# A change to a kernel

A Trainium2 kernel in raw Bass. Each change is traced through the code before it is run; then its result is given, and at the end why.

## The inputs

From the reference program:

~~~python
D_MODEL = 1024
BATCH = 1
SEQ = 256
DEPTH = 2
N_EVEN = (DEPTH + 1) // 2
N_ODD = DEPTH // 2
MLSTM_HEADS = 4
MLSTM_HEAD_DIM = 128
MLSTM_W = MLSTM_HEADS * MLSTM_HEAD_DIM
MLSTM_CHUNK = 128
CONV_K = 4
NSA_HEADS = 8
NSA_GROUPS = 2
NSA_HPG = NSA_HEADS // NSA_GROUPS
NSA_HEAD_DIM = 64
NSA_W = NSA_HEADS * NSA_HEAD_DIM
NSA_KV_W = NSA_GROUPS * NSA_HEAD_DIM
CMP_LEN = 32
CMP_STRIDE = 16
CMP_HIDDEN = 128
SEL_BLOCK = 64
SEL_TOPK = 16
WINDOW = 512
Q_BLOCK = 128
ROPE_THETA = 500000.0
ROPE_DIM = NSA_HEAD_DIM // 4
EVEN_MIX_W = MLSTM_W + NSA_W
MLSTM_SPLITS = (MLSTM_W,) * 5 + (MLSTM_HEADS, MLSTM_HEADS)
NSA_SPLITS = (NSA_W,) + (NSA_KV_W,) * 6 + (3 * NSA_HEADS, NSA_W)
MLSTM_COLS = sum(MLSTM_SPLITS)
NSA_COLS = sum(NSA_SPLITS)
EVEN_IN_COLS = MLSTM_COLS + NSA_COLS
HGRN_HEADS = 8
HGRN_HEAD_DIM = 128
HGRN_W = HGRN_HEADS * HGRN_HEAD_DIM
HGRN_CHUNK = 64
ODD_IN_COLS = 4 * HGRN_W
EPS = 1e-6
NEG = -1e30
DEPTH_2 = 1
N_META = 16
BLOCK = 128
HEAD_DIM = 64
D_FF = 2816
def setup_inputs(seed=0):
    out = dict(first_inputs(seed))
    for name, value in second_inputs(seed + 1).items():
        if name != "x":
            out[name + "_2"] = value
    return out
def setup_inputs(seed=0):
    import zlib
    import numpy as np
    out = dict(_drawn_inputs(seed))
    spreads = {}
    factors = {'mlstm_conv_b': 8.0,
     'mlstm_head_norm': 8.0,
     'nsa_q_norm': 8.0,
     'nsa_k_norm': 8.0,
     'cmp_k_pos': 8.0,
     'cmp_v_pos': 3.322,
     'hgrn_head_norm': 4.989,
     'ffn1_norm_2': 7.26,
     'mix_norm_2': 4.452,
     'rwkv_w_up_2': 4.806,
     'rwkv_k_k_2': 200.0,
     'rwkv_k_a_2': 3.846,
     'rwkv_lnx_w_2': 195.586,
     'rwkv_lnx_b_2': 194.794,
     'ffn2_norm_2': 27.916,
     'final_norm_2': 22.902}
    for name, (base, spread) in spreads.items():
        noise = np.random.default_rng([zlib.crc32(name.encode()), seed]).standard_normal(out[name].shape)
        drawn = base * np.exp(spread * noise) if base else spread * noise
        out[name] = __import__('jax').numpy.asarray(drawn.astype(out[name].dtype))
    for name, factor in factors.items():
        out[name] = (out[name] * factor).astype(out[name].dtype)
    return out
~~~

## The kernel

This version passes the check below. Parts that the changes do not touch are left out, as marked.

~~~python
from contextlib import ExitStack
import numpy as np
import concourse.bass as bass
from concourse import mybir
F32 = mybir.dt.float32
F32R = mybir.dt.float32r
BF16 = mybir.dt.bfloat16
U32 = mybir.dt.uint32
ALU = mybir.AluOpType
ACT = mybir.ActivationFunctionType
AX = mybir.AxisListType
P = 128
# ... lines 13 to 16 left out
TT = T + TM
# ... lines 18 to 20 left out
NCMP = 15
# ... lines 22 to 33 left out
GU_UNITS = 2 * FT
DN_UNITS = FT
P_UNITS = 26
# ... lines 37 to 44 left out
U_PO = U_P + P_UNITS
U_F2 = U_PO + KT
N_UNITS = U_F2 + GU_UNITS + DN_UNITS
E_KC, E_NQK, E_VSW, E_QK, E_V, E_SMALL, E_OZ, E_NZ = 0, 2, 8, 10, 18, 22, 23, 31
E_OWNER = "a" * 8 + "vv" + "a" * 8 + "vvvv" + "a" * 13
H_F, H_Q, H_Z0, H_IV, H_Z1 = 0, 8, 16, 17, 25
H_OWNER = "a" * 17 + "v" * 8 + "a" * 7
# ... lines 52 to 58 stand in the diff
G_H = G_EO + KT
G_HO = G_H + H_UNITS
G_F1 = G_HO + KT
G_P = G_F1 + GU_UNITS + KT
G_PO = G_P + P_UNITS
# ... lines 64 to 69 left out
def drained(owner, g):
    return OWNER[:g + 1].count(owner)
# ... lines 72 to 74 left out
    at, out = 0, {}
# ... lines 76 to 79 left out
VEC, NVEC = _offsets([
    ("norm0", 8), ("norm1", 8), ("ffn1", 8), ("mix", 8), ("ffn2", 8), ("final", 8),
    ("ev_b", 35), ("conv_w", 32), ("conv_b", 8), ("mnorm", 4), ("nqk", 6), ("kcn", 1),
    ("fp_b", 8), ("qp_b", 8), ("z_b", 8), ("lb0", 8), ("lb1", 8), ("hnorm", 8),
    ("mu", 14), ("nmu", 14), ("w0", 4), ("a0", 4), ("k_k", 4), ("k_a", 4), ("r_k", 4), ("lnx_w", 4), ("lnx_b", 4),
# ... lines 85 to 87 left out
CST, NCST = _offsets([
    ("ident", 128), ("ones", 128), ("blk", 128), ("nge", 128),
    ("nones", 128), ("rwmask", 192), ("rwtail", 192), ("rlev", 6 * 64), ("rlevt", 64), ("istack", 64),
# ... lines 91 to 93 left out
def constants():
# ... lines 95 to 100 left out
    put("ones", np.ones((P, P)))
    put("blk", (row // 64 == col // 64) * 1.0)
    put("nge", (row >= col) * -1.0)
    put("nones", -np.ones((P, P)))
    put("le", (row <= col) * 1.0)
    put("gt", (row > col) * 1.0)
    def rope(pos):
# ... lines 108 to 110 left out
        cos, sin = np.ones((P, len(pos))), np.zeros((P, len(pos)))
# ... lines 112 to 151 left out
def pack(i):
# ... lines 153 to 166 left out
    at = [0]
# ... lines 168 to 189 left out
    rows = np.concatenate([r(512)] + [512 + pair[j] for j in range(4)])
    units(f["ev_w_out"][0][rows])
    od = f["od_w_in"][0]
    for lo, hi in ((0, D), (2 * D, 3 * D), (3 * D, 3 * D + P), (D, 2 * D), (3 * D + P, 4 * D)):
# ... lines 194 to 284 left out
def program(nc, stream, vec_d, row_d, mat_d, cst_d, x_d, out_d):
    with ExitStack() as ctx:
# ... lines 287 to 289 left out
        def S(name):
            for engine, names in ONCE.items():
                if name in names:
                    name = engine + "_once"
            if name not in sems:
                sems[name] = ctx.enter_context(nc.semaphore(name))
            return sems[name]
# ... lines 297 to 307 left out
        mixT = sb("mixT", [P, KT, TT])
# ... lines 309 to 311 left out
        cst = sb("cst", [P, CST1])
        eps = sb("eps", [P, 4])
        ident_bf = sb("ident_bf", [P, P], BF16)
        later_bf = sb("later_bf", [P, P], BF16)
        before_bf = sb("before_bf", [P, P], BF16)
        notyet_bf = sb("notyet_bf", [P, P], BF16)
        rstd = sb("rstd", [P, TT])
        ps = ctx.enter_context(nc.psum_tensor("ps", [P, 8, 512], F32))
# ... lines 320 to 392 left out
        AR = hT[:].rearrange("p (m w) t -> p m w t", w=2)
        BK = sq[:].rearrange("p (m w) t -> p m w t", w=2)
# ... lines 395 to 397 left out
        sbq = sb("sbq", [P, 4, TT], at=att)
        sbk = sb("sbk", [P, 4, 3 * P], at=att)
        sbv = sb("sbv", [P, 4, 3 * P], at=att)
        sbvt = sb("sbvt", [P, 3, 512], at=att)
        zl = sb("zl", [P, 2, 432], at=att)
        zp = sb("zp", [P, 2, 432], at=att)
        zA = sb("zA", [P, 2, 432], at=att)
# ... lines 405 to 420 left out
        tailA = tail[:, 0:128].rearrange("p (w t) -> p w t", w=2)
        tailB = tail[:, 128:256].rearrange("p (w t) -> p w t", w=2)
# ... lines 423 to 426 left out
        def C(name, n=P, rows=P):
            at = CST[name]
            return cst[0:rows, at:at + n] if at < CST1 else cst1[0:rows, at - CST1:at - CST1 + n]
# ... lines 430 to 435 left out
            def step(ins, sem=own):
                key = next((e for e, names in ONCE.items() if sem in names), sem)
                n[key] = n.get(key, 0) + 1
                assert key == sem or once(sem)[1] == n[key], sem
                ins.then_inc(S(sem), 1)
                eng.wait_ge(S(sem), n[key])
# ... lines 442 to 444 left out
        def _(sp):
            sp.dma_start(xT[:], x_d).then_inc(S("x_in"), 16)
            sp.dma_start(vec[:], vec_d).then_inc(S("early_in"), 16)
            sp.dma_start(cst[:, 0:2 * P], cst_d[:, 0:2 * P]).then_inc(S("early_in"), 16)
# ... lines 449 to 451 left out
            sp.dma_start(cst[:, 2 * P:], cst_d[:, 2 * P:CST1]).then_inc(S("consts_in"), 16)
# ... lines 453 to 466 left out
        def _(pool):
# ... lines 468 to 490 left out
                else:
                    nc.gpsimd.tensor_tensor(d[:, :, 0:b], cv[:, :, 0:b], cv[:, :, b - 1:b].broadcast_to([P, n, b]),
                                            ALU.subtract).then_inc(S("lev_d"), 1)
                    nc.gpsimd.tensor_copy(d[:, :, b:], cv[:, :, b:]).then_inc(S("lev_d"), 1)
# ... lines 495 to 501 stand in the diff
                    if li == 0:
                        pool.wait_ge(S("r_n0"), 2)
                        pool.wait_ge(S("r_n0t"), 1)
                    if li >= 2:
# ... lines 506 to 521 left out
        def _(pe):
            def mm(out, lhsT, rhs, start=True, stop=True):
                return nc.tensor.matmul(out, lhsT, rhs, start=start, stop=stop, skip_group_check=True)
# ... lines 525 to 531 left out
            def bank(g):
                if g >= MM_BANKS:
                    who = OWNER[g - MM_BANKS]
                    pe.wait_ge(S("drained_" + who), drained(who, g - MM_BANKS))
# ... lines 536 to 552 left out
            def token_pair(u, g, ready):
# ... lines 554 to 556 left out
                wh, wl = [w[:, u % SLOTS:u % SLOTS + 2, :] for w in (whi, wlo)]
                for tt in range(2):
                    for k in range(KT):
                        pe.wait_ge(S(ready[0]), ready[1] + k + 1)
                        tok, at = slice(TM + tt * P, TM + tt * P + P), slice(k * P, (k + 1) * P)
# ... lines 562 to 575 stand in the diff
                           24: second_layer, 26: kc_ss, 28: kc_rot, 30: forget_sums, 32: gate_rows}
                feature_pair(U_E, G_E, TM, ready)
                for j in range(2, E_UNITS):
                    if j in (E_VSW, E_V, E_V + 2):
# ... lines 580 to 611 left out
            def transposed():
                pe.wait_ge(S("drained_a"), drained("a", G_E + E_SMALL))
# ... lines 614 to 634 left out
            def forget_sums():
# ... lines 636 to 638 left out
                mm(ps[:, 4, 4:8], C("ones"), gl[:, 3, 0:4], False, True).then_inc(S("bcum"), 1)
# ... lines 640 to 646 left out
            def mlstm():
# ... lines 648 to 650 left out
                pe.wait_ge(S("drained_a"), drained("a", G_EO - 1))
                def front(h):
# ... lines 653 to 657 left out
                    mm(ps[:, b + 1, 0:P], ident_bf[:], before_bf[:], False, True)
                    mm(ps[:, b + 1, T:T + P], one, rows4[:, 2, P:T], True, False)
                    mm(ps[:, b + 1, T:T + P], ident_bf[:], before_bf[:], False, True)
# ... lines 661 to 663 left out
                def back(h):
# ... lines 665 to 669 left out
                    for out, l0, l1 in ((0, vtok[:, 0, h * P:(h + 1) * P], vtok[:, 1, h * P:(h + 1) * P]),
                                        (T, C("ones"), C("ones"))):
# ... lines 672 to 679 left out
            def attention():
# ... lines 681 to 688 left out
                def scores(n):
                    qt, g = n // 2, n % 2
                    nk = P * (qt + 1)
                    for i in range(4):
# ... lines 693 to 695 left out
                        for kind in range(2):
                            o = kind * T
                            mm(ps[:, i, o:o + nk], q, nqk[64 * g:64 * g + 64, 4 + kind, 0:nk], True, False)
                            m = mm(ps[:, i, o + nk - P:o + nk], ident_bf[:], later_bf[:], False, True)
# ... lines 700 to 732 left out
                for n in range(5):
                    if n < 4:
                        scores(n)
                    if n == 0:
                        pe.wait_ge(*once("mh_sq"))
                        for j in range(2):
                            m = mm(ps[:, 4 + j, :], C("ones"), rs[:, 2 * j:2 * j + 2, :].rearrange("p a b -> p (a b)"))
# ... lines 740 to 756 left out
            def hgrn():
                for lev in range(9):
                    q = qkl[:, lev % 2, :].rearrange("p (h t w) -> p h t w", h=8, t=2)
                    pe.wait_ge(S("lev_qk"), 2 * lev + 2)
                    if lev < 8:
                        b0 = 4 * ((lev + 1) % 2)
                        if lev == 1:
                            pe.wait_ge(S("drained_a"), drained("a", G_HO - 1))
                            pe.wait_ge(S("drained_v"), drained("v", G_HO - 1))
# ... lines 766 to 790 left out
                for j in range(4):
                    if j % 2 == 0:
                        pe.wait_ge(*once(("hg_sq", "hg_sq2")[j // 2]))
                    m = mm(ps[:, j, :], C("ones"), dif[:, 0, j * 512:(j + 1) * 512])
# ... lines 795 to 797 left out
            def ffn(tag, u0, g0, first):
                d0 = drained("v", g0 - 1)
                def gate_up(it, f4):
                    for j in range(2 * f4, 2 * f4 + 2):
                        pe.wait_ge(S("w_split"), it * 8 + (u0 + j + 1))
                        pe.wait_ge(S("drained_v"), it * 8 + (d0 + j - 3))
                        s = (u0 + j) % SLOTS
                        for k in range(KT):
                            at = slice(k * P, (k + 1) * P)
# ... lines 807 to 817 left out
                for m in range(KT):
                    b = bank(g0 + GU_UNITS + m)
                    for k in range(FT):
# ... lines 821 to 826 left out
                        last = mm3(ps[:, b, 0:TT], wh[:, n % KT, :], wl[:, n % KT, :], fH[:, k, :], fL[:, k, :],
                                   k == 0, k == FT - 1)
                        if n % KT == KT - 1:
                            last.then_inc(S("w_used"), 1)
            def mixer_in():
                between = {3: decay_rates, 5: learning_rates, 8: key_lengths}
                feature_pair(U_P, G_P, 0, ("norm_h", 3 * KT))
                for j in range(2, P_UNITS):
                    feature_tile(U_P + j, G_P + j, 0, ("norm_h", 3 * KT))
                    if j in between:
# ... lines 837 to 848 stand in the diff
                    m = mm(ps[:, 4 + j, 0:TT], mat[0:32, MAT["wup"] + j * P:MAT["wup"] + (j + 1) * P], pr[0:32, 12, 1:1 + TT])
                m.then_inc(S("lora_w"), 1)
            def learning_rates():
                pe.wait_ge(*once("decay_th"))
                for j in range(4):
                    m = mm(ps[:, 4 + j, 0:TT], mat[32:64, MAT["wup"] + j * P:MAT["wup"] + (j + 1) * P], pr[32:64, 12, 1:1 + TT])
                m.then_inc(S("lora_a"), 1)
            def key_lengths():
                pe.wait_ge(*once("a_th"))
                pe.wait_ge(*once("kk_sq"))
# ... lines 859 to 878 stand in the diff
                    pe.wait_ge(S("sb_v"), j)
# ... lines 880 to 906 stand in the diff
                    return AR[halves[a], j, w, 64 * c:64 * c + 64]
                def bk(a, j, c, w):
                    return BK[halves[a], j, w, 64 * c:64 * c + 64]
                for p in range(2):
# ... lines 911 to 916 left out
                pe.wait_ge(S("r_tail"), 2)
                for a in range(2):
                    mm(ps[halves[a], 4, 256:320], tailA[halves[a], 0, :], tailB[halves[a], 0, :])
                    for w in range(2):
                        m = mm(ps[halves[a], 4, w * 128:w * 128 + 128], tailB[halves[a], w, :],
                               tailA[halves[a], :, :].rearrange("p w t -> p (w t)"))
                m.then_inc(S("r_mats"), 1)
                for i, (p, a) in enumerate(((0, 0), (0, 1), (1, 0), (1, 1))):
                    b = (0, 2, 4, 0)[i]
                    if i >= 2:
                        pe.wait_ge(S("r_mask"), i - 1)
                    for j in whole:
                        for w in range(2):
                            for e in range(2):
                                c, at = 2 * p + e, (j % 2) * 256 + w * 128
                                m = mm(ps[halves[e], b + j // 2, at:at + 128].rearrange("p (w t) -> p w t", w=2), bk(a, j, c, w),
                                       AR[halves[a], j, :, 64 * c:64 * c + 64])
# ... lines 934 to 938 left out
                def alpha(p):
                    return lambda j: AR[:, j, 0, p * P:(p + 1) * P]
                def value(p):
                    return lambda j: pr[:, 8 + j, 1 + p * P:1 + (p + 1) * P]
                def key(p, w):
                    return lambda j: BK[:, j, w, p * P:(p + 1) * P]
                pe.wait_ge(S("r_mask"), 3)
                turned(3, alpha(0)).then_inc(S("r_tok"), 1)
                pe.wait_ge(S("r_mask"), 4)
                turned(5, value(0)).then_inc(S("r_tok"), 1)
                turned(4, alpha(1)).then_inc(S("r_tok"), 1)
                pe.wait_ge(S("r_n0"), 2)
                turned(6, value(1)).then_inc(S("r_tok"), 1)
                for a in range(2):
                    mm(ps[halves[a], 7, 0:64], tailA[halves[a], 0, :], C("istack", 64)[halves[a], :])
# ... lines 954 to 1007 left out
                for c in range(4):
# ... lines 1009 to 1013 left out
                    for j in whole:
                        for a in range(2):
                            hh, h = slice((2 * j + a) * 64, (2 * j + a) * 64 + 64), 8 * p + 2 * j + a
# ... lines 1017 to 1107 left out
        def _(act):
            step, act_n = in_order(act, "act_step")
            def func(out, in_, f, sem="act_step", **kw):
                step(nc.scalar.activation(out, in_, f, **kw), sem)
# ... lines 1112 to 1157 left out
            def high(v, it=0):
                act.wait_ge(S(f"w_ready{v % SLOTS}"), it * (8 // SLOTS * 16) + 16 * (v // SLOTS + 1))
                nc.scalar.activation(whi[:, v % SLOTS, :], ring[:, v % SLOTS, :], ACT.Copy).then_inc(S("w_high"), 1)
# ... lines 1161 to 1163 left out
            before_norm = {"norm1": ("drained_v", drained("v", G_EO - 1)), "ffn1": ("drained_v", drained("v", G_HO - 1)),
                           "mix": ("drained_v", drained("v", G_F1 + GU_UNITS - 1)), "ffn2": ("drained_v", drained("v", G_PO - 1)),
                           "final": ("drained_v", drained("v", G_F2 + GU_UNITS - 1))}
            def drain(g, out, width=T, bias=None, rows=P):
                act.wait_ge(S("w_used"), used_by(g))
                kw = {"bias": bias} if bias is not None else {}
                func(out, ps[0:rows, g % MM_BANKS, 0:width], ACT.Identity, "drained_a", **kw)
            def even_in():
# ... lines 1172 to 1181 left out
                for j in range(E_UNITS):
                    if E_OWNER[j] == "a":
                        drain(G_E + j, dst[j], bias=V("ev_b", j))
# ... lines 1185 to 1221 left out
            def mlstm():
# ... lines 1223 to 1226 left out
                for h in range(5):
                    if h < 4:
# ... lines 1229 to 1234 left out
                        func(mE[:, h % 2, T:T + P], ps[:, b + 1, T:T + P], ACT.Exp, "mlstm_e", scale=-1.0,
                             bias=gl[:, 5, 4 + h:5 + h])
# ... lines 1237 to 1246 left out
            def attention():
                act.wait_ge(*once("cmp_sub"))
                func(pc[:], pc[:], ACT.Exp, "cmp_e")
                turn = [0]
                for n in range(5):
                    if n < 4:
                        qt = n // 2
                        nk = P * (qt + 1)
                        for i in range(4):
# ... lines 1256 to 1258 left out
                            for kind in range(2):
                                func(prob[:, n % 2, i, kind * T:kind * T + nk], ps[:, i, kind * T:kind * T + nk], ACT.Exp, "att_exp",
                                     bias=pst[:, n % 2, i, kind:kind + 1], accum_out=pst[:, n % 2, i, 2 + kind:3 + kind])
                    if n == 0:
                        heads()
                    if n >= 1:
                        for j in range(1 + 2 * ((n - 1) // 2 + 1)):
# ... lines 1266 to 1268 left out
                            rows = NCMP if j == 0 else P
                            func(pt[0:rows, t % 2, :], ps[0:rows, 4 + t % 2, :], ACT.Copy, "att_pt")
                mix_high("mix_x", 0, range(4, KT), TM)
            def hgrn_in():
                act.wait_ge(*once("lb_arg"))
                func(lbs[:, 0, :], lbs[:, 0, :], ACT.Tanh, "lb_th", scale=0.5)
                for j in range(H_UNITS):
                    if H_OWNER[j] == "a":
                        dst, bias, m = ((fF, "fp_b", j), (fQ, "qp_b", j - H_Q), (fZ, "z_b", j - H_Z0 - (8 if j > H_Z0 else 0)))[min(j // 8, 2)]
                        drain(G_H + j, dst[:, m, :], bias=V(bias, m))
                    ahead(U_H + j)
                    if H_OWNER[j] == "a":
                        if j == 7:
                            func(dif[:, 1, :].rearrange("p (a b) -> p a b", a=8), fF[:], ACT.Tanh, "f_th", scale=0.5)
                            act.wait_ge(S("f_ready"), 8)
                            func(fF[:], fF[:], ACT.Ln, "f_log")
                        if j == 15:
                            act.wait_ge(*once("f_read"))
                            func(dif[:, 1, :].rearrange("p (a b) -> p a b", a=8), fQ[:], ACT.Tanh, "q_th", scale=0.5)
                        if j == H_UNITS - 2:
                            powers((0,))
            def powers(levels):
                for lev in levels:
# ... lines 1292 to 1294 left out
                    func(d[:, :, 0:b], d[:, :, 0:b], ACT.Exp, "lev_e", scale=-1.0)
                    func(d[:, :, b:], d[:, :, b:], ACT.Exp, "lev_e")
            def hgrn():
                powers(range(1, 8))
                act.wait_ge(S("lev_s"), 4 * 8)
                func(qkl[:, 1, :].rearrange("p (a b) -> p a b", a=8), fZ, ACT.Tanh, "z_th", scale=0.5)
# ... lines 1301 to 1305 left out
                for i in range(2):
                    act.wait_ge(*once(("hg_ss", "hg_ss2")[i]))
                    r = dif[:, 1, i * 1024:(i + 1) * 1024]
                    func(r, ps[:, 2 * i:2 * i + 2, :].rearrange("p a b -> p (a b)"), ACT.Ln, scale=1.0 / P, bias=eps[:, 0:1])
                    func(r, r, ACT.Exp, ("hg_rs", "hg_rs2")[i], scale=-0.5)
                mix_high("mix_x", 4, range(KT), TM)
            def ffn(u0, g0, first):
                d0 = drained("v", g0 - 1)
                def gate(it, f4):
                    act.wait_ge(S("w_used"), it * 8 + (u0 + 2 * f4 + 1))
                    act.wait_ge(S("drained_v"), it * 8 + (d0 + 2 * f4 + 1 - 8))
                    nc.scalar.activation(fth[:, f4, :], ps[:, (g0 + 2 * f4) % MM_BANKS, 0:TT], ACT.Tanh,
                                         scale=0.5).then_inc(S("ffn_th"), 1)
# ... lines 1319 to 1326 left out
            def mixer_in():
                def lora():
                    act.wait_ge(S("drained_v"), drained("v", G_P + 1))
                    func(pr[0:32, 12, 1:1 + TT], pr[0:32, 12, 1:1 + TT], ACT.Tanh, "lora_th")
                    func(pr[:, 13, 1:1 + TT], pr[:, 13, 1:1 + TT], ACT.Tanh, "g_th", scale=0.5)
                def decay_rates():
                    act.wait_ge(*once("lora_w"))
                    for j in range(4):
                        func(pD[:, j, :], ps[:, 4 + j, 0:TT], ACT.Tanh, "decay_th" if j == 3 else "act_step", scale=0.5, bias=V("w0", j))
                def learning_rates():
                    act.wait_ge(*once("lora_a"))
                    for j in range(4):
                        func(pA[:, j, :], ps[:, 4 + j, 0:TT], ACT.Tanh, "a_th" if j == 3 else "act_step", scale=0.5, bias=V("a0", j))
# ... lines 1340 to 1343 left out
                def key_lengths():
                    act.wait_ge(*once("kk_n2"))
                    func(pT[:], pT[:], ACT.Ln, scale=2.0 ** 20)
                    func(pT[:], pT[:], ACT.Exp, "kk_rs", scale=-0.5, bias=eps[:, 3:4])
                def decay_products():
                    act.wait_ge(*once("cum"))
                    func(pT[:], pC[:], ACT.Exp, "e_c")
                def decay_quotients():
                    act.wait_ge(*once("cum_x"))
                    func(pD[:], pD[:], ACT.Exp, "e_cx")
                def decay_inverses():
                    func(pC[:], pC[:], ACT.Exp, "e_nc", scale=-1.0)
                between = {2: lora, 3: decay_rates, 5: learning_rates, 7: key_squares, 9: key_lengths,
                           14: decay_products, 15: decay_quotients, 17: decay_inverses}
                stick = {"q": sbq, "k": sbk, "v": sbv}
                n_shift = 0
                for j in range(P_UNITS):
                    act.wait_ge(S("w_used"), used_by(G_P + j))
                    now = ps[:, (G_P + j) % MM_BANKS, 0:TT]
                    if P_RWKV[j] is None:
                        kind, m = P_STICK[j]
                        func(stick[kind][:, m, 0:TT], now, ACT.Copy, "drained_a", scale=0.125 if kind == "q" else 1.0)
                    else:
                        if n_shift == 0:
                            act.wait_ge(S("sb_pad"), 3)
                        if n_shift >= 4:
                            before = [g for g in range(j) if P_RWKV[g] is not None][n_shift - 4]
                            act.wait_ge(S("drained_v"), drained("v", G_P + before))
# ... lines 1372 to 1401 stand in the diff
                pair = lambda p: slice(8 * p, 8 * p + 8)
                by_head = lambda b: ps[:, b, :].rearrange("p (h j) -> p h j", j=64)
                for p in range(2):
                    act.wait_ge(S("r_ab"), 2)
                    func(rN0[:, pair(p), :], ps[:, 6:8, p * 256:(p + 1) * 256].rearrange("p a (j t) -> p a j t", j=4), ACT.Copy, "r_n0")
                for i, (out, b) in enumerate(((rWA[:, pair(0), 64:128], 3), (tokv[:, pair(0), :], 5),
                                              (rWA[:, pair(1), 64:128], 4), (tokv[:, pair(1), :], 6))):
                    act.wait_ge(S("r_tok"), i + 1)
                    func(out, by_head(b), ACT.Copy, "r_tokc")
                act.wait_ge(S("r_tok"), 5)
                func(rWA[:, 16, 64:128], ps[:, 7, 0:64], ACT.Copy)
                func(tokv[:, 16, :], ps[:, 7, 64:128], ACT.Copy, "r_tokc")
                for g, b in ((0, 3), (1, 4)):
                    act.wait_ge(S("r_w"), g + 1)
                    func(rWA[:, pair(g), 0:64], by_head(b), ACT.Copy, "r_wc")
                act.wait_ge(S("r_w"), 3)
                func(rWA[:, 16, 0:64], ps[:, 5, 0:64], ACT.Copy, "r_wc")
                for li, b in enumerate(RW_LEVELS):
                    for g in groups_at(b):
                        q0, n = RW_GROUPS[g]
                        act.wait_ge(S("r_x"), level_count(li, g))
                        func(rX[:, q0:q0 + n, :], ps[:, (0, 1, 7)[g], 0:64 * n].rearrange("p (q t) -> p q t", q=n), ACT.Copy, "r_xc")
                for g, b in ((0, 0), (1, 4)):
                    act.wait_ge(S("r_u"), g + 1)
                    func(rUM[:, pair(g), :].rearrange("p (b h) t -> p b h t", b=2),
                         ps[:, b:b + 2, :].rearrange("p b (h t) -> p b h t", h=4), ACT.Copy, "r_uc")
                act.wait_ge(S("r_u"), 3)
                func(rUM[:, 16, :], ps[:, 7, 0:P], ACT.Copy, "r_uc")
                for p in range(2):
                    act.wait_ge(S("r_r"), p + 1)
                    for e in range(2):
                        at = 128 * p + 64 * e
                        func(yT[:, :, at:at + 64], ps[:, 4 * p + e, 256:512].rearrange("p (j t) -> p j t", j=4), ACT.Copy,
                             "r_y0c" if e else "act_step")
                act.wait_ge(S("r_r"), 3)
                func(yT[:, :, 256:TT], ps[:, 0, 64:128].rearrange("p (j t) -> p j t", j=4), ACT.Copy, "r_y0c")
# ... lines 1438 to 1441 left out
                func(pT[:], ps[:, 0:4, 0:TT], ACT.Ln, scale=1.0 / 64, bias=eps[:, 1:2])
                func(pT[:], pT[:], ACT.Exp, "gn_rs", scale=-0.5)
# ... lines 1444 to 1458 left out
            squares_behind("final", U_F2 + GU_UNITS, DN_UNITS, G_F2 + GU_UNITS, 0, TT)
        @block.vector
        def _(dve):
# ... lines 1462 to 1469 left out
            def stt(out, a, s, b, op0, op1, sem="dve_step"):
                step(nc.vector.scalar_tensor_tensor(out=out, in0=a, scalar=s, in1=b, op0=op0, op1=op1), sem)
# ... lines 1472 to 1474 left out
            def norm(tag, c0, n, w):
# ... lines 1476 to 1482 left out
                split = tag != "final"
# ... lines 1484 to 1494 left out
            def mix_low(n, k, c0):
                dve.wait_ge(S("mix_hi"), n)
                tt(aL[:, k, c0:TT], mixT[:, k, c0:TT], aH[:, k, c0:TT].bitcast(F32), ALU.subtract, "mix_split")
            def mix_split(k, c0):
                step(nc.vector.tensor_copy(aH[:, k, c0:TT], mixT[:, k, c0:TT]))
                tt(aL[:, k, c0:TT], mixT[:, k, c0:TT], aH[:, k, c0:TT].bitcast(F32), ALU.subtract, "mix_split")
            def setup():
                for j, v in enumerate((EPS, LNX_EPS, 1.0, 10 * float(np.log(2.0)))):
                    step(nc.vector.memset(eps[:, j:j + 1], v), "setup")
                step(nc.vector.memset(qkpre[:, :, 0:3], 0.0), "setup")
            def masks():
                dve.wait_ge(S("consts_in"), 64)
                step(nc.vector.tensor_copy(ident_bf[:], C("ident")), "setup")
                ts(before_bf[:], C("gt"), BIG, None, ALU.mult, sem="setup")
                ts(notyet_bf[:], C("nge"), BIG, None, ALU.mult, sem="setup")
                ts(later_bf[:], C("nge"), 1.0, -BIG, ALU.add, ALU.mult, sem="setup")
# ... lines 1511 to 1515 left out
            def drain_pair(g, outs, off):
                dve.wait_ge(S("w_used"), used_by(g + 1))
                for j, out in enumerate(outs):
                    src = ps[:, (g + 1) % MM_BANKS, :].rearrange("p (t u n) -> p t u n", t=2, u=2)[:, :, j, :]
                    tt(out, src, mid(row[:, off + j * P:off + (j + 1) * P], 2), ALU.add, "drained_v")
            def convolved(j):
                dve.wait_ge(S("drained_a"), drained("a", G_E + E_QK + j))
# ... lines 1523 to 1621 left out
            def attention():
# ... lines 1623 to 1641 left out
                for n in range(5):
# ... lines 1643 to 1658 left out
                    if n >= 1:
                        qt, g = (n - 1) // 2, (n - 1) % 2
                        dve.wait_ge(S("att_av"), n)
                        rows = slice(64 * g, 64 * g + 64)
# ... lines 1663 to 1670 left out
            def residual(tag, g0, c0, scale=1.0):
                for m in range(KT):
# ... lines 1673 to 1675 left out
                    stt(xT[:, m, c0:TT], ps[:, (g0 + m) % MM_BANKS, 0:TT - c0], scale, xT[:, m, c0:TT], ALU.mult, ALU.add, "drained_v")
            def hgrn_in():
# ... lines 1678 to 1698 left out
                stt(fQ[:], t8, 1.0, fQ[:], ALU.add, ALU.mult, "q_ready")
# ... lines 1700 to 1703 left out
            def hgrn():
# ... lines 1705 to 1734 left out
                stt(fZ, qkl[:, 1, :].rearrange("p (a b) -> p a b", a=8), 1.0, fZ, ALU.add, ALU.mult)
                for h in range(KT + 1):
                    at = slice(h * T, (h + 1) * T)
                    if h in (0, 4):
                        dve.wait_ge(*once(("hg_rs", "hg_rs2")[h // 4]))
                        half = slice(h * T, (h + 4) * T)
                        tt(dif[:, 1, half], dif[:, 1, half], ps[:, 4 + h // 2:6 + h // 2, :].rearrange("p a b -> p (a b)"), ALU.mult)
                    if h < KT:
                        stt(mixT[:, h, TM:TT], dif[:, 1, at], V("hnorm", h), fZ[:, h, :], ALU.mult, ALU.mult, "mix_x")
                    if h >= 1:
                        mix_low(4 + h, h - 1, TM)
            def ffn(u0, g0, first):
                d0 = drained("v", g0 - 1)
                def pair(it, f4, f):
                    half, prod = fhalf[:], fact[:, f4 % 2, :]
                    dve.wait_ge(S("ffn_th"), it * 4 + (first + f4 + 1))
                    dve.wait_ge(S("drained_v"), it * 8 + (d0 + 2 * f4))
                    nc.vector.scalar_tensor_tensor(out=half, in0=fth[:, f4, :], scalar=1.0,
                                                   in1=ps[:, (g0 + 2 * f4) % MM_BANKS, 0:TT], op0=ALU.add,
                                                   op1=ALU.mult).then_inc(S("drained_v"), 1)
                    dve.wait_ge(S("drained_v"), it * 8 + (d0 + 2 * f4 + 1))
                    dve.wait_ge(S("w_used"), it * 8 + (u0 + 2 * f4 + 2))
                    nc.vector.tensor_tensor(prod, half, ps[:, (g0 + 2 * f4 + 1) % MM_BANKS, 0:TT],
                                            ALU.mult).then_inc(S("drained_v"), 1)
                    dve.wait_ge(S("drained_v"), it * 8 + (d0 + 2 * f4 + 2))
# ... lines 1760 to 1769 left out
                dve.wait_ge(S("drained_v"), d0 + GU_UNITS)
                dve_n["drained_v"] += GU_UNITS
                residual("mix" if first == 0 else "final", g0 + GU_UNITS, 0, 0.25)
            def mixer_in():
# ... lines 1774 to 1792 left out
                def scaled_keys():
                    stt(k, pT[:], 1.0, k, ALU.add, ALU.mult)
                    tt(pA[:], pA[:], pK[:], ALU.mult)
                def cumulative():
# ... lines 1797 to 1799 left out
                def exclusive():
                    tt(pD[:], pC[:], pD[:], ALU.subtract, "cum_x")
                def rho():
                    dve.wait_ge(*once("e_c"))
                    step(nc.vector.tensor_copy(eL[:, :, 0:4], pT[:, :, RW_CHUNK - 1:4 * RW_CHUNK:RW_CHUNK]))
                    tt(AR[:, :, 1, :], pr[:, 0:4, 1:1 + TT], pT[:], ALU.mult)
                def alpha():
                    dve.wait_ge(*once("e_cx"))
                    stt(AR[:, :, 0, :], pK[:], -1.0, pD[:], ALU.mult, ALU.mult)
                def beta():
                    dve.wait_ge(*once("e_nc"))
# ... lines 1811 to 1818 stand in the diff
                n_shift = 0
                for j in range(P_UNITS):
                    i = P_RWKV[j]
                    if i is not None:
                        dve.wait_ge(S("shift"), n_shift + 1)
                        stt(pr[:, i, 1:1 + TT], ps[:, (G_P + j) % MM_BANKS, 0:TT], V("nmu", i), pS[:, n_shift % 4, 0:TT],
                            ALU.mult, ALU.add, "drained_v")
                        n_shift += 1
# ... lines 1827 to 1851 stand in the diff
                dve.wait_ge(S("r_fill"), 2)
                dve.wait_ge(S("r_mats"), 1)
                step(nc.vector.tensor_copy(rN0[:, 16, :], ps[:, 4, 256:320]), "r_n0t")
                step(nc.vector.copy_predicated(rGI[:, 0, 16, :], first, ps[:, 4, 0:64]))
# ... lines 1856 to 1884 left out
                def queries(p):
                    dve.wait_ge(S("r_y0"), p + 1)
                    for e in range(2):
                        at = 128 * p + 64 * e
                        tt(rR[:, :, at:at + 64], quarter(4 * p + e, 0), AR[:, :, 1, at:at + 64], ALU.add, "r_r" if e else "dve_step")
# ... lines 1890 to 1897 left out
                tt(rR[:, :, 256:TT], quarter(0, 0, TM), AR[:, :, 1, 256:TT], ALU.add, "r_r")
# ... lines 1899 to 1903 left out
                for j in range(4):
                    if j == 0:
                        dve.wait_ge(*once("gn_mean"))
                    stt(yT[:, j, :], ps[:, j, 0:TT], -1.0 / 64, yT[:, j, :], ALU.mult, ALU.add, "gn_d")
# ... lines 1908 to 1910 left out
                for j in range(4):
                    stt(yT[:, j, :], yT[:, j, :], V("lnx_w", j), pT[:, j, :], ALU.mult, ALU.mult)
                    stt(yT[:, j, :], yT[:, j, :], V("lnx_b", j), pK[:, j, :], ALU.add, ALU.add)
                    if j == 0:
                        dve.wait_ge(*once("g_out"))
                    tt(mixT[:, 4 + j, :], yT[:, j, :], ps[:, 4 + j, 0:TT], ALU.mult, "mix_x")
# ... lines 1917 to 1937 left out
            norm("final", 0, TT, "final")
_ORDER = ("stream", "vec", "row", "mat", "cst", "x")
# ... lines 1940 to 1951 left out
~~~

## The check

Each version is built for the chip and then run in the instruction-level simulator with its race detector on. The run must end, and the outputs must be finite and agree with the reference within bounds. A version can fail by a data race, a semaphore race, a deadlock, NaN or inf, wrong values, a read of memory that it has not written, or a refusal by the build. The simulator fills memory that was never written with NaN and refuses most reads of bytes that still belong to an earlier tile.

## Change 1, to the kernel above

~~~diff
--- before.py
+++ after.py
@@ -52,7 +52,7 @@
 P_RWKV = [12, 13, 4, 5, 6, 7, 0, 1, 2, 3] + [None] * 12 + [8, 9, 10, 11]
 P_STICK = [None] * 10 + [(n, j) for j in range(4) for n in "qkv"] + [None] * 4
 P_OWNER = "".join("a" if t is None else "v" for t in P_RWKV)
-P_Z = {12: 0, 13: 1, 15: 2, 16: 3, 18: 4, 19: 5, 21: 6, 22: 7}
+P_Z = {12: 0, 15: 1, 18: 2, 21: 3}
 P_VT = {13: 0, 16: 1, 19: 2, 22: 3}
 G_E = 0
 G_EO = G_E + E_UNITS
@@ -495,7 +495,7 @@
             def inverse_starts():
                 one = C("istack", 64).unsqueeze(1).broadcast_to([P, 17, 64])
                 pool.wait_ge(S("bk_ready"), 2)
-                pool.wait_ge(S("sb_out"), 8)
+                pool.wait_ge(S("sb_out"), 4)
                 for i in range(2):
                     nc.gpsimd.tensor_copy(rGI[:, i], one).then_inc(S("r_fill"), 1)
                 for li in range(5):
@@ -562,14 +562,21 @@
                         m = mm3(ps[:, b, tt * T:(tt + 1) * T], aH[:, k, tok], aL[:, k, tok],
                                 wh[:, :, at], wl[:, :, at], k == 0, k == KT - 1)
                 m.then_inc(S("w_used"), 2)
+            def filler(n):
+                for _ in range(n):
+                    mm(ps[:, 6, 0:432], C("ones"), cst[:, 0:432])
             def norm(tag, n):
                 i = NORMS.index(tag)
                 if i == 0:
                     pe.wait_ge(S("early_in"), 32)
+                else:
+                    filler(1)
                 pe.wait_ge(S("norm_sum"), (KT - 2) * (i + 1))
                 mm(ps[:, 7, 0:n], C("ones"), sq[:, 0, 0:n], True, False)
                 pe.wait_ge(S("norm_sq"), KT * (i + 1))
                 mm(ps[:, 7, 0:n], C("ones"), sq[:, KT - 1, 0:n], False, True).then_inc(S("norm_ss"), 1)
+                if i and tag != "final":
+                    filler(3)
             def even_in():
                 ready = ("norm_h", 0)
                 between = {13: queries_ss, 15: queries_rot, 17: doubled, C_AFTER - 1: compress, 23: transposed,
@@ -837,12 +844,12 @@
                         between[j]()
                     if j in P_Z:
                         stick_logits(P_Z[j])
+                    if j - 3 in P_Z:
+                        stick_outputs(P_Z[j - 3])
                     if j in P_VT:
                         stick_values(P_VT[j], G_P + j - 1)
-                    if j - 1 in P_Z:
-                        stick_sums(P_Z[j - 1])
                     if j - 2 in P_Z:
-                        stick_outputs(P_Z[j - 2])
+                        stick_sums(P_Z[j - 2])
             def decay_rates():
                 pe.wait_ge(*once("lora_th"))
                 for j in range(4):
@@ -859,20 +866,21 @@
                 for j in range(4):
                     m = mm(ps[:, 4 + j, 0:TT], C("blk"), pT[:, j, :])
                 m.then_inc(S("kk_ss"), 1)
-            def stick_logits(h):
-                a, j, z = 64 * (h % 2), h // 2, ps[:, 4 + h % 2, :]
-                pe.wait_ge(S("drained_a"), drained("a", G_P + 11 + 3 * j))
-                if h == 0:
+            def stick_logits(m):
+                pe.wait_ge(S("drained_a"), drained("a", G_P + 11 + 3 * m))
+                if m == 0:
                     pe.wait_ge(S("sb_pad"), 2)
                     pe.wait_ge(*once("kk_n2"))
-                if h >= 2:
-                    pe.wait_ge(S("sb_A"), h - 1)
-                mm(z[:, 0:272], sbk[a:a + 64, j, 0:P], sbq[a:a + 64, j, :], True, False)
-                mm(z[:, 272:416], sbk[a:a + 64, j, P:2 * P], sbq[a:a + 64, j, P:TT], False, False)
-                mm(z[:, 416:432], sbk[a:a + 64, j, 2 * P:3 * P], sbq[a:a + 64, j, 2 * P:TT], False, False)
-                mm(z[:, 0:128], ident_bf[:], notyet_bf[:], False, False)
-                mm(z[:, 272:400], ident_bf[:], notyet_bf[:], False, False)
-                mm(z[:, 416:432], ident_bf[:], notyet_bf[:, 0:16], False, False).then_inc(S("sb_z"), 1)
+                else:
+                    pe.wait_ge(S("sb_A"), m)
+                for lo, hi, k in ((0, 272, 0), (272, 416, 1), (416, 432, 2)):
+                    for e in range(2):
+                        rows = slice(64 * e, 64 * e + 64)
+                        mm(ps[:, 4 + e, lo:hi], sbk[rows, m, k * P:(k + 1) * P], sbq[rows, m, k * P:TT], k == 0, False)
+                for lo, hi in ((0, 128), (272, 400), (416, 432)):
+                    for e in range(2):
+                        last = mm(ps[:, 4 + e, lo:hi], ident_bf[:], notyet_bf[:, 0:hi - lo], False, False)
+                last.then_inc(S("sb_z"), 1)
             def stick_values(j, g):
                 pe.wait_ge(S("drained_a"), drained("a", g))
                 if j:
@@ -880,27 +888,30 @@
                 for tt in range(3):
                     m = nc.tensor.transpose(ps[:, 6, tt * P:(tt + 1) * P], sbv[:, j, tt * P:(tt + 1) * P], C("ident"))
                 m.then_inc(S("sb_vt"), 1)
-            def stick_sums(h):
-                z, s = ps[:, 4 + h % 2, :], zp[:, h % 2, :]
-                pe.wait_ge(S("sb_sp"), h + 1)
-                mm(z[:, 0:272], C("nge"), s[:, 0:272], False, False)
-                mm(z[:, 128:272], C("nones"), s[:, 272:416], False, False)
-                mm(z[:, 256:272], C("nones"), s[:, 416:432], False, False)
-                mm(z[:, 272:416], C("nge"), s[:, 272:416], False, False)
-                mm(z[:, 400:416], C("nones"), s[:, 416:432], False, False)
-                mm(z[:, 416:432], C("nge"), s[:, 416:432], False, True).then_inc(S("sb_rest"), 1)
-            def stick_outputs(h):
-                o, A = ps[64 * (h % 2):64 * (h % 2) + 64, 7, :], zA[:, h % 2, :]
-                pe.wait_ge(S("sb_A"), h + 1)
-                pe.wait_ge(S("sb_v"), h // 2 + 1)
-                if h >= 2:
-                    pe.wait_ge(S("sb_out"), h - 1)
-                mm(o[:, 0:272], sbvt[:, 0, h * 64:h * 64 + 64], A[:, 0:272], True, False)
-                mm(o[:, 128:272], sbvt[:, 1, h * 64:h * 64 + 64], A[:, 272:416], False, False)
-                mm(o[:, 256:272], sbvt[:, 2, h * 64:h * 64 + 64], A[:, 416:432], False, True).then_inc(S("sb_av"), 1)
+            def stick_sums(m):
+                pe.wait_ge(S("sb_sp"), m + 1)
+                for e in range(2):
+                    z, s = ps[:, 4 + e, :], zp[:, e, :]
+                    mm(z[:, 0:272], C("nge"), s[:, 0:272], False, False)
+                    mm(z[:, 128:272], C("nones"), s[:, 272:416], False, False)
+                    mm(z[:, 256:272], C("nones"), s[:, 416:432], False, False)
+                    mm(z[:, 272:416], C("nge"), s[:, 272:416], False, False)
+                    mm(z[:, 400:416], C("nones"), s[:, 416:432], False, False)
+                    last = mm(z[:, 416:432], C("nge"), s[:, 416:432], False, True)
+                last.then_inc(S("sb_rest"), 1)
+            def stick_outputs(m):
+                pe.wait_ge(S("sb_A"), m + 1)
+                pe.wait_ge(S("sb_v"), m + 1)
+                if m:
+                    pe.wait_ge(S("sb_out"), m)
+                for lo, a0, a1, k in ((0, 0, 272, 0), (128, 272, 416, 1), (256, 416, 432, 2)):
+                    for e in range(2):
+                        at = (2 * m + e) * 64
+                        last = mm(ps[64 * e:64 * e + 64, 7, lo:272], sbvt[:, k, at:at + 64], zA[:, e, a0:a1], k == 0, k == 2)
+                last.then_inc(S("sb_av"), 1)
             def rwkv():
                 pe.wait_ge(S("bk_ready"), 2)
-                pe.wait_ge(S("sb_out"), 8)
+                pe.wait_ge(S("sb_out"), 4)
                 halves = [slice(64 * i, 64 * i + 64) for i in range(2)]
                 whole = range(4)
                 def ar(a, j, c, w):
@@ -1372,30 +1383,26 @@
                         func(pS[:, n_shift % 4, 1:1 + TT], now, ACT.Identity, "shift", scale=V("mu", P_RWKV[j]))
                         n_shift += 1
                     if j in P_Z:
-                        h = P_Z[j]
-                        z, l = ps[:, 4 + h % 2, 0:432], zl[:, h % 2, :]
-                        act.wait_ge(S("sb_z"), h + 1)
-                        if h >= 2:
-                            act.wait_ge(S("sb_sp"), h - 1)
-                        func(l, z, ACT.Abs)
-                        func(l, l, ACT.Exp, scale=-1.0)
-                        func(l, l, ACT.Ln, "sb_ln", bias=eps[:, 2:3])
+                        m = P_Z[j]
+                        act.wait_ge(S("sb_z"), m + 1)
+                        func(zl[:], ps[:, 4:6, 0:432], ACT.Abs)
+                        func(zl[:], zl[:], ACT.Exp, scale=-1.0)
+                        func(zl[:], zl[:], ACT.Ln, "sb_ln", bias=eps[:, 2:3])
                     if j in P_VT:
                         m = P_VT[j]
                         act.wait_ge(S("sb_vt"), m + 1)
                         func(sbvt[:, :, m * P:(m + 1) * P], ps[:, 6, 0:3 * P].rearrange("p (t n) -> p t n", t=3), ACT.Copy, "sb_v")
-                    if j - 1 in P_Z:
-                        h = P_Z[j - 1]
-                        act.wait_ge(S("sb_rest"), h + 1)
-                        if h >= 2:
-                            act.wait_ge(S("sb_av"), h - 1)
-                        func(zA[:, h % 2, :], ps[:, 4 + h % 2, 0:432], ACT.Exp, "sb_A")
+                    if j - 2 in P_Z:
+                        m = P_Z[j - 2]
+                        act.wait_ge(S("sb_rest"), m + 1)
+                        if m:
+                            act.wait_ge(S("sb_av"), m)
+                        func(zA[:], ps[:, 4:6, 0:432], ACT.Exp, "sb_A")
                     ahead(U_P + j)
-                    if j - 2 in P_Z:
-                        h = P_Z[j - 2]
-                        a = 64 * (h % 2)
-                        act.wait_ge(S("sb_av"), h + 1)
-                        func(mixT[a:a + 64, h // 2, :], ps[a:a + 64, 7, 0:TT], ACT.Copy, "sb_out")
+                    if j - 3 in P_Z:
+                        m = P_Z[j - 3]
+                        act.wait_ge(S("sb_av"), m + 1)
+                        func(mixT[:, m, :], ps[:, 7, 0:TT], ACT.Copy, "sb_out")
                     if j in between:
                         between[j]()
             def rwkv():
@@ -1811,8 +1818,12 @@
                     tt(BK[:, :, 0, :], pA[:], pC[:], ALU.mult, "bk_ready")
                 def kappa():
                     tt(BK[:, :, 1, :], k, pC[:], ALU.mult, "bk_ready")
+                def tails():
+                    for w in range(2):
+                        step(nc.vector.tensor_copy(tailA[:, w, :].rearrange("p (j t) -> p j t", j=4), AR[:, :, w, 256:TT]))
+                        step(nc.vector.tensor_copy(tailB[:, w, :].rearrange("p (j t) -> p j t", j=4), BK[:, :, w, 256:TT]), "r_tail")
                 between = {5: (raw_keys, decay_rates), 7: (learning_rates,), 9: (key_lengths,), 10: (keys,), 11: (scaled_keys,),
-                           13: (cumulative,), 14: (exclusive,), 16: (rho,), 17: (alpha,), 19: (beta,), 20: (kappa,)}
+                           13: (cumulative,), 14: (exclusive,), 16: (rho,), 17: (alpha,), 18: (beta,), 19: (kappa,), 20: (tails,)}
                 step(nc.vector.memset(sbk[:, :, TT:], 0.0), "sb_pad")
                 step(nc.vector.memset(sbv[:, :, TT:], 0.0), "sb_pad")
                 step(nc.vector.memset(pS[:, :, 0:1], 0.0), "sb_pad")
@@ -1827,25 +1838,22 @@
                     for part in between.get(j, ()):
                         part()
                     if j in P_Z:
-                        h = P_Z[j]
-                        dve.wait_ge(S("sb_ln"), h + 1)
-                        if h >= 2:
-                            dve.wait_ge(S("sb_rest"), h - 1)
-                        stt(zp[:, h % 2, :], ps[:, 4 + h % 2, 0:432], 0.0, zl[:, h % 2, :], ALU.max, ALU.add, "sb_sp")
+                        m = P_Z[j]
+                        dve.wait_ge(S("sb_ln"), m + 1)
+                        if m:
+                            dve.wait_ge(S("sb_rest"), m)
+                        stt(zp[:], ps[:, 4:6, 0:432], 0.0, zl[:], ALU.max, ALU.add, "sb_sp")
             def rwkv():
                 def late(li):
                     if li < 4:
                         if li == 0:
-                            dve.wait_ge(S("sb_out"), 8)
+                            dve.wait_ge(S("sb_out"), 4)
                         mix_split(li, 0)
                         ts(pK[:, li, :], pr[:, li, 1:1 + TT], V("r_k", li), None, ALU.mult)
                         tt(pK[:, li, :], pK[:, li, :], pr[:, 4 + li, 1:1 + TT], ALU.mult, "bonus_in" if li == 3 else "dve_step")
                     else:
                         dve.wait_ge(*once("g_th"))
                         ts(pr[:, 13, 1:1 + TT], pr[:, 13, 1:1 + TT], 0.5, 0.5, ALU.mult, ALU.add, "g_in")
-                for w in range(2):
-                    step(nc.vector.tensor_copy(tailA[:, w, :].rearrange("p (j t) -> p j t", j=4), AR[:, :, w, 256:TT]))
-                    step(nc.vector.tensor_copy(tailB[:, w, :].rearrange("p (j t) -> p j t", j=4), BK[:, :, w, 256:TT]), "r_tail")
                 step(nc.vector.tensor_copy(tailV[:].rearrange("p (j t) -> p j t", j=4), pr[:, 8:12, 1 + 256:1 + TT]))
                 first = C("rlevt", 64).bitcast(U32)
                 second = C("rlev", 6 * 64)[:, 0:64].bitcast(U32)
~~~

### Trace

1. The hunks, in order.
- `P_Z` goes from eight heads to four pairs at units 12, 15, 18, 21. `P_VT` stays at 13, 16, 19, 22.
- Pool `inverse_starts`: the `sb_out` wait goes 8 to 4.
- PE `norm`: new `filler`, writing PSUM bank 6, columns 0:432, from `C("ones")` and `cst[:, 0:432]`.
- PE `mixer_in`: outputs at j-3 (before values), sums at j-2.
- PE stick functions: pairs in banks 4 and 5 (logits), bank 7 (outputs); `sb_z`, `sb_rest`, `sb_av` now count to 4. PE `rwkv` waits `sb_out` 4.
- ACT: `zl`, `zA`, `mixT[:, m, :]` per pair; the `sb_sp` wait goes.
- DVE: `tails` moves to unit 20, beta to 18, kappa to 19; `zp` per pair; the tail copies leave `rwkv`; `late` waits `sb_out` 4.

2. Filler operands. `mm(ps[:, 6, 0:432], C("ones"), cst[:, 0:432])` writes 1728 bytes, inside a 2 KiB bank. Both operands are F32 in SBUF. Columns 0:432 cover ident, ones, blk and part of nge; the passing code already reads nge through `C`. Are columns 256:432 loaded? Their DMA raises `consts_in`. The filler is skipped at i == 0, and before i == 1 the PE has consumed `before_bf` and `later_bf`, which DVE makes after `consts_in` reaches 64. The PE wait for those lies in unprinted lines, as does `CST1`.

3. Can the filler hit a bank-6 reader? Unit banks are `g % MM_BANKS`; the `d0 + j - 3` wait shows four, so 0 to 3. Bank 6 is read in the mixers. hgrn's last read is `ps[:, 4 + h // 2:6 + h // 2, :]` at h = 4 (banks 6, 7), feeding `mixT`; the output projection consumes the split of `mixT` for all k, and `norm("ffn1")` follows it on PE. In the third mixer, `ps[:, 4 + j, 0:TT]` at j = 2 feeds mixT chunk 6 before the projection and `ffn2`. The even layer has the same dependence through `mixT`. FFN units never use bank 6, so `mix` and `final` have no live reader.

4. Do the three fillers after `norm_ss` destroy anything? Bank 7 is untouched. The next bank-6 content comes from later PE matmuls, and the Trainium skill's TensorE page says matmuls start and complete in program order. Their readers wait for those later increments. Nobody reads the filler result.

5. Logits shapes. `TT` = 256 + 16 = 272. k = 0: columns 0:272, rhs `sbq[rows, m, 0:272]`. k = 1: 272:416, width 144, rhs 128:272. k = 2: 416:432, width 16, rhs 256:272. Mask widths are 128, 128, 16, equal to the old slices. These match the old heads 2m and 2m+1.

6. Interleaving of the two heads: does one start flag erase the other's partial sum? e = 0 goes to bank 4 and e = 1 to bank 5, and the PSUM page confines a first-matmul clear to one bank. The two 64-row tiles therefore never share a bank in the interleaved part. The outputs do share bank 7, but on partitions 0:64 and 64:128, which are separate quadrant pairs; the clear at k = 0 covers only the written quadrants. These are column tiles with K = 128, which the same page allows in one bank.

7. Outputs shapes. (0, 0:272), (128, 272:416), (256, 416:432): widths 272, 144, 16, matching `lo:272`. `at = (2 * m + e) * 64` is the old `h * 64`. `mixT[:, m, :]` gets both halves, as the old `a`, `h // 2` did.

8. First trips. PE 12: logits 0 wait for unit 11, `sb_pad` 2 and `kk_n2`; bank 5 is now touched one unit earlier, but old head 1 had no further wait either, and `kk_n2` is the count reached after the lengths in banks 4 to 7 are consumed (reader unprinted). ACT 12 waits `sb_z` 1 and gives `sb_ln` 1; DVE 12 gives `sb_sp` 1. PE 13 transposes values, ACT 13 gives `sb_v` 1. PE 14 sums wait `sb_sp` 1, then `sb_rest` 1. ACT 14 waits it and gives `sb_A` 1. PE 15: logits 1 wait `sb_A` 1, then outputs 0 wait `sb_A` 1 and `sb_v` 1. ACT 15: `sb_z` 2, then `sb_av` 1, `sb_out` 1. Every wait points back or to work that precedes it on the other queue.

9. Middle and last. PE 18: logits 2 need unit 17 and `sb_A` 2 (ACT 17, after `sb_rest` 2 of PE 17). Outputs 1 need `sb_v` 2 (ACT 16) and `sb_out` 1 (ACT 15). PE 21: `sb_A` 3 from ACT 20. PE 22 values need unit 21, drained at ACT 21. PE 23 sums, ACT 23 `sb_A` 4, PE 24 outputs 3, ACT 24 `sb_out` 4. The loop runs to 25, so all four complete and the three waits for 4 are met.

10. Single buffering. The removed `sb_sp` wait guarded `zl`: at ACT 15, can `zl` be overwritten while DVE reads it? ACT 14 already waited `sb_rest` 1, which PE raises only after `sb_sp` 1. `zp` at DVE 15: `dve.wait_ge(S("sb_rest"), m)` with m = 1 covers PE's reads. `zA` at ACT 17: `sb_av` 1 is awaited. Banks 4 and 5: DVE reads after `sb_ln`, PE sums write after `sb_sp`, ACT reads after `sb_rest`, and logits overwrite after `sb_A`. Bank 7: outputs m wait `sb_out` m. Bank 6: values wait `sb_v` j. No pair collides.

11. Two-bank operands. `ps[:, 4:6, 0:432]` is [P, 2, 432], same as `zl[:]` and `zp[:]`. The skill's errata page allows one instruction to read several PSUM banks. DVE has one PSUM input and one SBUF input, which is legal.

12. Moved DVE parts. beta at 18 waits `e_nc`, from ACT 17's end, which needs `sb_rest` 2 and so only DVE 15. No cycle. Kappa at 19 reads `k` and `pC`, final by then. In-place `pC` at ACT 17 follows `cum_x`, awaited at ACT 15.

13. `tails` at 20 reads AR (16, 17) and BK (18, 19), all stepped on DVE. `r_tail` still reaches 2, which PE awaits. `tailV` stays behind because `pr[:, 8:12]` arrives at units 22 to 25. Could `tail` alias a buffer live at units 20 to 25, such as `pS` or the stick buffers? Its allocation is left out. The old copies had no `sb_out` wait in front, so sharing with `zA` or `sbvt` would already have been unordered; sharing with `pS` cannot be excluded from the printed text.

14. Weighing. No fault follows from the printed lines. The riskiest new access is the single-buffered `zl` rewrite at ACT 15, closed by `act.wait_ge(S("sb_rest"), m + 1)` at unit 14. The residual risks are the unseen placement of `tail` and unprinted waits before the filler. The forecast is that this version passes.

Verdict before the run: it passes the check (chance of passing: 87 in 100).

### Result

The version failed with a data race.

~~~text
PsumBankConflict: PSUM bank conflict (core 0): PE WRITE(ps) and the earlier Activation READ(ps) both use PSUM bank 0, partitions 0-31, and nothing orders them: the earlier instruction is Activation instruction #522 and engine PE is only synchronized with Activation instructions through #521.
Prior Instruction I-9727 : ACT Activation wait:S[drained_v]>=92 out=[dt.float32@pS_set+274:[[1092, 128], [1, 272]]] in=[dt.float32@ps_set:[[4096, 128], [1, 272]], 0, dt.float32@vec_set+193:[[270, 128], [1, 1]], 0] func=ActivationFunctionType.Identity  update:S[shift]++1
Current Instruction I-5915 :  PE Matmult out=[dt.float32@ps_set:[[4096, 64], [1, 128]]] in=[dt.float32@hT_set:[[2176, 64], [272, 2], [1, 64]], dt.float32@sq_set:[[2176, 64], [1, 64]]] start_tensor_calc=True stop_tensor_calc=True tile_size=(64, 64) tile_position=(0, 0) 
~~~

## Trying a fix

The message sets PE's write of bank 0, partitions 0-31, against Activation #522, which PE is not synchronized with (only through #521). That activation writes `pS` at 274, slot 1, with scale column 193, which is `mu` plus 11: the shift of unit 25. PE's operands fit the `bk(a, j, c, w)` matmul after `pe.wait_ge(S("r_tail"), 2)`. Formerly DVE raised `r_tail` in `rwkv`, behind its unit-25 `stt`, which waits for that shift. Moving `tails` to unit 20 lost this order; `sb_out` 4 comes at ACT unit 24, before the shift. PE needs the last drains before writing banks 0 to 3. Waiting for `drained_v` through `G_PO - 1` covers both ACT's and DVE's reads, units 22 to 25, and keeps `tails` early.

~~~diff
--- before.py
+++ after.py
@@ -927,4 +927,5 @@
                     m.then_inc(S("r_ab"), 1)
                 pe.wait_ge(S("r_tail"), 2)
+                pe.wait_ge(S("drained_v"), drained("v", G_PO - 1))
                 for a in range(2):
                     mm(ps[halves[a], 4, 256:320], tailA[halves[a], 0, :], tailB[halves[a], 0, :])
~~~

DVE's unit-25 `stt` raises `drained_v` only after `shift` 14, so the wait orders PE after the named read and DVE's own. The awaited count is 96: the message's 92 counts through unit 9, and four RWKV units follow. PE has already issued the tiles feeding them, so no cycle appears; the residual increments come after this PE work. What remains is a second lost order, perhaps around the unprinted placement of `tail`, which seems less likely than a pass. Chance of passing: 90 in 100.

The patched version passed the check.

The run confirms that the added wait removes the reported conflict and that no further fault shows; the patched version was not run on a chip. It cures the fault. The wait also holds back the tail matmuls in bank 4, which at that point need only `r_tail`, so part of the overlap that the early copies allowed is given up. Directly before `for i, (p, a) in enumerate(...)` it would leave them free.

## Why change 1 failed

The deciding rule is the Trainium skill's, on its PSUM page: two engines that touch one bank and quadrant must be ordered, and no data dependence has to exist between them. Before the change the order rode on the place of the tail copies, after DVE's whole unit loop. A chip could raise `PSUM_COLLISION` or lose unit 25's product.

The trace in hindsight. Step 13 went wrong. It checked that "`r_tail` still reaches 2, which PE awaits" and which data the copies read, but took the semaphore to protect only those copies. It did not list what else the old position of the increment proved to PE. The printed code shows it: the old copies open DVE `rwkv`, after every `dve.wait_ge(S("shift"), n_shift + 1)`, and PE `rwkv` writes `b = (0, 2, 4, 0)[i]` soon after `r_tail`. The remark that sharing with `zA` or `sbvt` "would already have been unordered" is false for the same reason: the old copies came after `shift` 14, which ACT raises only after its last `sb_av` wait and `sb_out` 8, so PE's last reads of both were already ordered before them.

Step 9 rightly placed `sb_out` 4 at ACT's unit 24, but did not note that unit 25 still has a `shift` to come. Step 10 closed banks 4 to 7 and wrote "No pair collides", leaving out banks 0 to 3. Step 14's "No fault follows from the printed lines" is therefore false, and it ranked the `zl` rewrite and the placement of `tail` among the risks. The run of the patched version showed no fault from either.

To carry over. When the instruction that raises a semaphore is moved earlier in its queue, list what its engine did or waited for between the new position and the old one, PSUM reads of later loop trips included. For each access there that conflicts with one the waiter makes afterwards, check that another wait still orders the two, or add one.
